# A change to a kernel

A Trainium2 kernel in Tile. Each change is traced through the code before it is run; then its result is given, and at the end why.

## The inputs

From the reference program:

~~~python
D_MODEL = 1024
BATCH = 1
SEQ = 512
DEPTH = 2
GRID_W = 64
CTX_LEN = 256
HEAD_DIM = 64
NA_HEADS = 8
NA_WIN_ROWS = 8
NA_WIN_COLS = 16
GQA_Q_HEADS = 8
GQA_KV_HEADS = 2
Q_BLOCK = 128
ROPE_THETA = 10000.0
ROPE_AXIS_DIM = HEAD_DIM // 2
NA_DIM = NA_HEADS * HEAD_DIM
GQA_Q_DIM = GQA_Q_HEADS * HEAD_DIM
GQA_KV_DIM = GQA_KV_HEADS * HEAD_DIM
ATT_SPLITS = (NA_DIM, 2 * NA_DIM, 3 * NA_DIM, 3 * NA_DIM + GQA_Q_DIM, 3 * NA_DIM + GQA_Q_DIM + GQA_KV_DIM)
ATT_IN = 3 * NA_DIM + GQA_Q_DIM + 2 * GQA_KV_DIM
RWKV_HEADS = 8
RWKV_HEAD = 64
RWKV_DIM = RWKV_HEADS * RWKV_HEAD
DECAY_LORA = 32
ICLR_LORA = 32
GATE_LORA = 96
RWKV_GN_EPS = 64e-5
RWKV_IN = 4 * RWKV_DIM
MLSTM_HEADS = 4
MLSTM_HEAD = 128
MLSTM_DIM = MLSTM_HEADS * MLSTM_HEAD
MLSTM_CHUNK = 64
MLSTM_IN = 4 * MLSTM_DIM + 4 * MLSTM_HEADS
REC_IN = RWKV_IN + MLSTM_IN
D_MIX = NA_DIM + GQA_Q_DIM
N_EXPERTS = 64
TOP_K = 6
EXPERT_FF = 256
SHARED_FF = 256
ROUTED_SCALE = 2.5
MOE_BLOCK = 128
N_REC_LAYERS = DEPTH // 2
~~~

The reference program's inputs, by name, type and shape:

~~~text
x: float32 [1, 512, 1024]
c: float32 [1, 1024]
ctx: float32 [1, 256, 1024]
c_ctx: float32 [1024]
ada_w: float32 [2, 1024, 6144]
ada_b: float32 [2, 6144]
ln_g: float32 [2, 2, 1024]
ln_b: float32 [2, 2, 1024]
mix_w_out: float32 [2, 1024, 1024]
att_w_in: float32 [1, 1024, 2304]
na_rpb: float32 [1, 8, 15, 31]
qk_gain: float32 [1, 2, 64]
rec_w_in: float32 [1, 1024, 4112]
rwkv_mu: float32 [1, 6, 512]
rwkv_w0: float32 [1, 2, 512]
rwkv_w1: float32 [1, 2, 512, 32]
rwkv_w2: float32 [1, 2, 32, 512]
rwkv_a0: float32 [1, 2, 512]
rwkv_a1: float32 [1, 2, 512, 32]
rwkv_a2: float32 [1, 2, 32, 512]
rwkv_g1: float32 [1, 512, 96]
rwkv_g2: float32 [1, 96, 512]
rwkv_kvec: float32 [1, 2, 512]
rwkv_rk: float32 [1, 8, 64]
rwkv_gn: float32 [1, 2, 512]
mlstm_gate_b: float32 [1, 4, 4]
mlstm_norm: float32 [1, 512]
moe_router: float32 [2, 1024, 64]
moe_bias: float32 [2, 64]
moe_w1: float32 [2, 64, 1024, 256]
moe_w3: float32 [2, 64, 1024, 256]
moe_w2: float32 [2, 64, 256, 1024]
shared_w1: float32 [2, 1024, 256]
shared_w3: float32 [2, 1024, 256]
shared_w2: float32 [2, 256, 1024]
~~~

## The kernel

This version passes the check below. Parts that the changes do not touch are left out, as marked.

~~~python
import math
from contextlib import ExitStack
import numpy as np
import concourse.bass as bass
import concourse.tile as tile
from concourse import mybir
F32 = mybir.dt.float32
F32R = mybir.dt.float32r
BF16 = mybir.dt.bfloat16
I32 = mybir.dt.int32
AF = mybir.ActivationFunctionType
OP = mybir.AluOpType
# ... lines 13 to 17 left out
NLAT = 512
NCTX = 256
NTOK = NLAT + NCTX
# ... lines 21 to 69 left out
    qb, kb = (0, 16, 48), (0, 8, 32)
# ... lines 71 to 174 left out
def weave(*parts):
    at = [[0, n, late[0] if late else 0.0, g] for g, n, *late in parts]
    while at:
        a = min(at, key=lambda a: a[2] + (1 - a[2]) * (a[0] + 0.5) / a[1])
        a[0] += 1
        if next(a[3], "end") == "end":
            at.remove(a)
class Kern:
# ... lines 183 to 195 left out
    def bank(self, shape=(128, 512), dtype=F32):
        return self.ps.tile(list(shape), dtype, name="pb", tag="pb", bufs=4)
# ... lines 198 to 225 left out
    def ada(self, layer, n, pool, bufs):
# ... lines 227 to 230 left out
        for a in range(2):
            for g in range(4):
                nc.tensor.matmul(p[32 * g:32 * g + 32], self.c32[:, 4 * a + g, :], w[:, 4 * a + g, :],
                                 start=a == 0, stop=a == 1, tile_position=(0, 32 * g))
# ... lines 235 to 240 left out
        nc.vector.tensor_tensor(out, pc, self.ada_b[:, layer, 2 * n:2 * n + 2, None].to_broadcast([128, 2, 2]),
# ... lines 242 to 246 left out
    def row(self, pool, cols, name, bufs=None):
        nc = self.nc
        out = pool.tile([128, D], F32, name=name, tag=name, bufs=bufs or 1)
        for h in range(2):
            p = self.bank()
            for q in range(4):
                nc.tensor.matmul(p[:, q * 128:(q + 1) * 128], cols[:, 4 * h + q:4 * h + q + 1].to_broadcast([128, 128]),
# ... lines 254 to 256 left out
    def attention(self, mT):
# ... lines 258 to 298 left out
        def stack_q(p, half):
            q = ap.tile([128, NTOK], F32R, name="qs", tag="qs", bufs=3)
            a, b = (HI, LO) if half == 0 else (LO, HI)
# ... lines 302 to 304 left out
        def stack_k(p, half, pool, bufs):
            k1 = pool.tile([128, NTOK], F32R, name="k1", tag="k1", bufs=bufs)
            k2 = pool.tile([128, NTOK], F32R, name="k2", tag="k2", bufs=bufs)
            a, b = (HI, LO) if half == 0 else (LO, HI)
# ... lines 309 to 327 left out
        def pv(po, pTs, v, cols, sums, pr):
# ... lines 329 to 331 left out
            for c in range(n):
                for s in range(2):
                    nc.tensor.matmul(po[s * 64:s * 64 + 64], v[c][:, cols[s]:cols[s] + 64], pTs[s][:, c, :],
                                     start=c == 0, stop=c == n - 1, tile_position=(0, 64 * s))
            for s in range(2):
                nc.tensor.matmul(pr[s * 64:s * 64 + 64], rs[:, s:s + 1].to_broadcast([128, 64]), self.k_ident,
                                 start=True, stop=True, tile_position=(0, 64 * s))
# ... lines 339 to 342 left out
        def ctx_queries(Q, K, v, cols, out):
            po, pR = self.bank((128, 256)), self.bank((128, 256))
            for b in range(2):
                qs = slice(NLAT + b * 128, NLAT + (b + 1) * 128)
                pTs, sums = [], small(2, "sum")
                for s in range(2):
# ... lines 349 to 353 left out
                    P = ap.tile([128, NTOK], F32, name="P", tag="P", bufs=3)
                    nc.scalar.activation(P[:, :256], S, AF.Exp, bias=nm, scale=0.125, accum_out=sums[:, s:s + 1])
                    pTs.append(transposed(P, 2))
                pv(po[:, b * 128:(b + 1) * 128], pTs, v, cols, sums, pR[:, b * 128:(b + 1) * 128])
            close_block(po, pR, out)
        bp = tc.alloc_tile_pool(name="gqa", bufs=1)
# ... lines 360 to 364 left out
        for a in range(2):
            nc.vector.tensor_tensor(rot[:, a, 0], rope[:, 0], gain[:, a, 0][:, None, :].to_broadcast([128, 4, 64]),
                                    op=OP.mult)
            nc.vector.tensor_tensor(rot[:, a, 1], rope[:, 1], gain[:, a, 1][:, None, :].to_broadcast([128, 4, 64]),
# ... lines 369 to 388 left out
        for t in range(6):
            n = qk[:, t]
            nc.vector.tensor_tensor(n, n, ss[:, t][:, :, None].to_broadcast([128, 10, 64]), op=OP.mult)
            for a, hs in ((0, slice(0, 8)), (1, slice(8, 10))):
                m = n[:, hs]
                w = [128, hs.stop - hs.start, 64]
                if t < 4:
# ... lines 396 to 398 left out
                    for e in range(2):
                        nc.gpsimd.tensor_tensor(t2[:, :, :, e], m2[:, :, :, 1 - e],
                                                rt[:, None, :, e].to_broadcast([128, w[1], 32]), op=OP.mult)
                    nc.vector.tensor_tensor(m, m, rot[:, a, 0, t][:, None, :].to_broadcast(w), op=OP.mult)
                    nc.vector.tensor_tensor(m, m, t2.rearrange("p h d e -> p h (d e)"), op=OP.add)
                else:
                    nc.vector.tensor_tensor(m, m, gain[:, a, 0][:, None, :].to_broadcast(w), op=OP.mult)
# ... lines 406 to 413 left out
        for g in range(4):
# ... lines 415 to 419 left out
            for b in range(4):
                pTs, sums = [], small(2, "sum")
                qs = slice(b * 128, (b + 1) * 128)
                for s in range(2):
# ... lines 424 to 429 left out
                    P = ap.tile([128, NTOK], F32, name="P", tag="P", bufs=3)
                    nc.scalar.activation(P, S, AF.Exp, bias=nm, scale=0.125, accum_out=sums[:, s:s + 1])
                    pTs.append(transposed(P, 6))
# ... lines 433 to 451 left out
        def vtiles(b):
            lat = {0: [va[:, 0], va[:, 1]], 1: [vs[:, 0], vs[:, 1]], 2: [vs[:, 1], vs[:, 2]],
                   3: [va[:, 2], va[:, 3]]}[b]
            return lat + [va[:, 4], va[:, 5]]
        for g in range(4):
# ... lines 457 to 469 left out
            for b in range(4):
                pTs, sums = [], small(2, "sum")
                qs = slice(b * 128, (b + 1) * 128)
                for s in range(2):
# ... lines 474 to 484 left out
                    P = ap.tile([128, NTOK], F32, name="P", tag="P", bufs=3)
                    ac = small(2, "ac")
                    nc.scalar.activation(P[:, 0:256], sl, AF.Exp, bias=nm, scale=1.0, accum_out=ac[:, 0:1])
                    nc.scalar.activation(P[:, 256:512], S[:, 256:512], AF.Exp, bias=nm, scale=0.125,
                                         accum_out=ac[:, 1:2])
                    nc.vector.tensor_tensor(sums[:, s:s + 1], ac[:, 0:1], ac[:, 1:2], op=OP.add)
                    pTs.append(transposed(P, 4))
# ... lines 492 to 508 left out
    def layer_tail(self, layer, mT, x_in, finish):
# ... lines 510 to 513 left out
        with ExitStack() as es:
# ... lines 515 to 530 left out
            rk = mo.tile([128, nt, NE], F32, name="rk")
            mask = mo.tile([128, nt, NE], BF16, name="mask")
            aux = mo.tile([128, nt, NE, 6], BF16, name="aux")
            nc.vector.tensor_copy(aux[:, :, :, 0:3], self.k_aux[:, :nt, None, :].to_broadcast([128, nt, NE, 3]))
# ... lines 535 to 735 left out
            for n, k in enumerate((0, 2)):
                nc.tensor.matmul(po[:, n], oc[:, k:k + 1].to_broadcast([128, 128]), self.k_ident, start=True, stop=True)
# ... lines 738 to 780 left out
        py = self.pair()
# ... lines 782 to 800 left out
    def scratch(self):
# ... lines 802 to 806 left out
        for n in range(2):
# ... lines 808 to 810 left out
            if n:
                nc.sync.dma_start(self.rows[n][NLAT:NTOK].rearrange("(a p) d -> p a d", p=128),
                                  z[:, None, :].to_broadcast([128, 2, D]))
            nc.sync.dma_start(self.acc[n].rearrange("(a p) d -> p a d", p=128),
                              z[:, None, :].to_broadcast([128, 7, D]))
        zp.release()
    def recurrent(self, x, new_mT):
        tc, nc, i = self.tc, self.nc, self.i
        with ExitStack() as es:
            bp = es.enter_context(tc.tile_pool(name="rec", bufs=1))
# ... lines 821 to 827 left out
            self.k_bsel = kc["bsel"]
# ... lines 829 to 832 left out
            self.c_kv, self.c_rk, self.c_gb = cols[:, 10:12], cols[:, 12], rc[:, 52:53]
# ... lines 834 to 838 left out
            R = {}
            R["r"] = bp.tile([128, 4, NLAT], F32, name="r")
            R["k"] = bp.tile([128, 4, NTOK], F32, name="k")
            R["v"] = bp.tile([128, 4, NTOK], F32, name="v")
            R["low"] = bp.tile([128, NTOK], F32, name="low")
            R["sg"] = bp.tile([96, NLAT], F32, name="sg")
            R["rn"] = bp.tile([128, 6, 8], F32, name="rn")
            nkv = bp.tile([128, 4], F32, name="nkv")
            nc.vector.tensor_scalar(nkv, self.c_kv[:, 0], -1.0, None, op0=OP.mult)
            with ExitStack() as es2:
                ml = es2.enter_context(tc.tile_pool(name="ml", bufs=1))
                with ExitStack() as es3:
                    M = self.rec_project(es3, x, ml, R, mu2)
# ... lines 852 to 856 left out
            self.rwkv(R, kv1, nkv, mT, Y)
        return mT
    def rec_project(self, es, x, ml, R, mu2):
# ... lines 860 to 923 left out
        for j in range(4):
            cur = shifted(12 + j, (CT, LT))
            for n in (3, 4, 5):
                z = tp.tile([128, NTOK], F32, name="z", tag="z", bufs=2)
                for sl in ((CT, LT) if n < 5 else (LT,)):
# ... lines 929 to 931 left out
                    else:
                        a = 64 * (n - 3)
                        for c0 in (0, 256, 512):
                            if sl.start <= c0 < sl.stop:
                                nc.tensor.matmul(pl[a:a + 64, c0:c0 + 256], lw[:, j, a:a + 64], z[:, c0:c0 + 256],
                                                 start=j == 0 and c0 != 256, stop=j == 3, tile_position=(0, a),
                                                 skip_group_check=True)
        nc.scalar.activation(R["low"][0:64], pl[0:64], AF.Tanh)
        nc.vector.tensor_copy(R["low"][64:128], pl[64:128])
        nc.scalar.activation(R["sg"], pg, AF.Sigmoid)
        ss = R["rn"]
        for j in range(4):
            cur = shifted(j, (LT,))
            mix(cur, 0, j, LT, R["r"][:, j])
        pss = self.bank((128, 6, 8))
        for j in range(4):
            cur = shifted(4 + j, (CT, LT))
            for sl in (CT, LT):
                mix(cur, 1, j, sl, R["k"][:, j, sl])
            sq = tp.tile([128, NTOK], F32, name="z", tag="z", bufs=2)
            nc.scalar.activation(sq, R["k"][:, j], AF.Square, scale=self.c_kv[:, 0, j:j + 1])
            for t in range(6):
                nc.tensor.matmul(pss[:, t, 2 * j:2 * j + 2], sq[:, t * 128:(t + 1) * 128], self.k_bsel,
# ... lines 955 to 958 left out
        for j in range(4):
            cur = shifted(8 + j, (CT, LT))
            for sl in (CT, LT):
                mix(cur, 2, j, sl, R["v"][:, j, sl])
# ... lines 963 to 972 left out
        for h in range(4):
            project(20 + h, lambda sl, p: self.copy(M["kT"][:, h, sl], p))
            for t0 in (0, 3):
                p = self.bank((128, 3, 128))
                for t in range(3):
                    nc.tensor.transpose(p[:, t], M["kT"][:, h, (t0 + t) * 128:(t0 + t + 1) * 128], self.k_ident)
                self.copy(M["kt"][:, t0:t0 + 3, h], p)
            vT = tp.tile([128, NTOK], F32, name="z", tag="z", bufs=2)
            project(24 + h, lambda sl, p: self.copy(vT[:, sl], p))
            for t0 in (0, 3):
                p = self.bank((128, 3, 128))
                for t in range(3):
                    nc.tensor.transpose(p[:, t], vT[:, (t0 + t) * 128:(t0 + t + 1) * 128], self.k_ident)
                self.copy(M["v"][:, t0:t0 + 3, h, 0:128], p)
# ... lines 987 to 992 left out
    def mlstm(self, tp, M):
# ... lines 994 to 1001 left out
        fr, lf, t0 = rows("fr"), rows("lf"), rows("t0")
        nc.vector.tensor_copy(fr, G[64:128])
        nc.scalar.activation(t0, fr, AF.Abs)
        nc.scalar.activation(t0, t0, AF.Exp, scale=-1.0)
        nc.scalar.activation(t0, t0, AF.Ln, bias=1.0, scale=1.0)
        nc.vector.scalar_tensor_tensor(lf, fr, 0.0, t0, op0=OP.min, op1=OP.subtract)
        reset = t0
# ... lines 1009 to 1036 left out
        ws, wi = rows("t0"), rows("b")
        nc.vector.tensor_tensor(c6(ws), c6(g), mend[:, :, None].to_broadcast([64, 6, 128]), op=OP.subtract)
        nc.scalar.activation(ws, ws, AF.Exp)
        nc.vector.tensor_tensor(c6(wi), mst[:, :, None].to_broadcast([64, 6, 128]), c6(Mx), op=OP.subtract)
# ... lines 1041 to 1050 left out
        for hd in range(8):
            r = 32 * (hd // 4) + hd % 4
            nc.tensor.matmul(pw[:, hd], self.k_ident[0:64, r:r + 1].to_broadcast([64, 128]), wc, start=True, stop=True)
# ... lines 1054 to 1057 left out
        for d in range(2):
            for h in range(4):
                r = 32 * d + h
                p = self.bank()
                nc.tensor.matmul(p, self.k_ident[0:64, r:r + 1].to_broadcast([64, 128]), Mx[:, NCTX:],
# ... lines 1063 to 1065 left out
        for n in range(6):
            for h in range(4):
                for d in range(2):
                    c, r, hd = order[d][n], 32 * d + h, 4 * d + h
                    if c >= 2:
                        lat = slice((c - 2) * 128, (c - 1) * 128)
                        e = tp.tile([128, 128], F32, name="me", tag="me", bufs=4)
                        nc.vector.scalar_tensor_tensor(e, nM[h, d][:, lat], C[:, 0, c, r:r + 1], neg[:, d],
# ... lines 1074 to 1076 left out
                        nc.tensor.matmul(ps, M["kT"][:, h, c * 128:(c + 1) * 128], M["qT"][:, h, lat],
# ... lines 1078 to 1081 left out
                        nc.tensor.matmul(pn[:, 1], M["qT"][:, h, lat], cn[h, d], start=True, stop=True)
# ... lines 1083 to 1087 left out
                        nc.vector.tensor_tensor(dn[:, 0:1], dn[:, 0:1], C[:, 3, c, r:r + 1], op=OP.max)
                        nc.vector.reciprocal(dn[:, 1:2], dn[:, 0:1])
                        hs = M["h"][:, c - 2, h]
                        if n <= 3:
                            nc.vector.tensor_scalar(hs, u[:, 0:128], dn[:, 1:2], None, op0=OP.mult)
                        else:
                            nc.vector.scalar_tensor_tensor(hs, u[:, 0:128], dn[:, 1:2], hs, op0=OP.mult, op1=OP.add)
                    if n == 5:
                        continue
                    wv = tp.tile([128, 129], F32, name="wv", tag="wv", bufs=4)
                    nc.scalar.activation(wv, M["v"][:, c, h], AF.Copy, scale=C[:, 1, c, r:r + 1])
                    pc = self.bank((128, 129))
                    nc.tensor.matmul(pc, M["kt"][:, c, h], wv, start=True, stop=True)
                    new = tp.tile([128, 129], F32, name="cn", tag=f"cn{h}{d}", bufs=2)
                    if n == 0:
                        nc.vector.tensor_copy(new, pc)
                    else:
                        nc.vector.scalar_tensor_tensor(new, cn[h, d], WC[:, hd, c:c + 1], pc, op0=OP.mult, op1=OP.add)
                    cn[h, d] = new
    def mlstm_out(self, tp, M, mT):
        nc = self.nc
        nr = tp.tile([128, 512], F32, name="nr")
        nc.sync.dma_start(nr, self.i["rec_norm"][0].partition_broadcast(128))
        H = M["h"]
        ss = tp.tile([128, 4, 4], F32, name="hs")
        for t in range(4):
            sq = tp.tile([128, 4, 128], F32, name="hq", tag="hq", bufs=2)
            nc.scalar.activation(sq, H[:, t], AF.Square)
            nc.vector.tensor_reduce(ss[:, t], sq, axis=AX.X, op=OP.add)
        nc.vector.tensor_scalar(ss, ss, 1.0 / 128, 1e-6, op0=OP.mult, op1=OP.add)
        nc.scalar.activation(ss, ss, AF.Sqrt)
        nc.vector.reciprocal(ss, ss)
        for t in range(4):
            nc.vector.tensor_tensor(H[:, t], H[:, t], ss[:, t, :, None].to_broadcast([128, 4, 128]), op=OP.mult)
            nc.gpsimd.tensor_tensor(H[:, t], H[:, t], nr.rearrange("p (h v) -> p h v", h=4), op=OP.mult)
            p = self.bank((128, 4, 128))
            for h in range(4):
                nc.tensor.transpose(p[:, h], H[:, t, h], self.k_ident)
            for h in range(4):
                dst = mT[:, 4 + h].rearrange("p (c r) -> p r c", r=8)[:, 2 * t:2 * t + 2]
                nc.vector.tensor_tensor(dst, p[:, h].rearrange("p (r c) -> p r c", r=2),
                                        M["so"][:, h, t * 128:(t + 1) * 128].rearrange("p (r c) -> p r c", r=2),
                                        op=OP.mult)
    def rwkv(self, R, kv1, nkv, mT, Y):
        tc, nc, i = self.tc, self.nc, self.i
        LAM = -math.exp(-0.5)
        mult, add = OP.mult, OP.add
        es = ExitStack()
        gp = es.enter_context(tc.tile_pool(name="rk", bufs=1))
        up = gp.tile([128, 512], F32, name="up")
        nc.sync.dma_start(up, i["rec_up"])
        g2 = gp.tile([96, 512], F32, name="g2")
        nc.sync.dma_start(g2, i["rec_g2"])
        gn = gp.tile([128, 2, 256], F32, name="gn")
        nc.sync.dma_start(gn, i["rec_gn"])
        reset = gp.tile([128, 512], F32, name="reset")
        nc.gpsimd.memset(reset, 1.0)
        nc.gpsimd.memset(reset[:, 0:512:64], 0.0)
        T0 = gp.tile([128, 2, 2, 8, 64], F32, name="T0")
        flatA = self.dr.tile([2 * 8 * 8192 + 4096], F32, name="dA")
        flatT = self.dr.tile([2 * 2 * 8 * 8192 + 4096], F32, name="dT")
        nc.gpsimd.memset(T0, 0.0)
        def square(f, n):
            return f[n * 65536:(n + 1) * 65536].rearrange("(m p t) -> p m t", m=8, p=128)
        def blocks(f, n, b):
            at = n * 65536 + b * 1040
            return f[at:at + 65536].rearrange("(m s t) -> m s t", m=16, s=64)[:, 0:16, 0:16]
        for o in range(2):
            nc.sync.dma_start(flatT[o * 131072:(o + 1) * 131072].rearrange("(n m p t) -> p n m t", n=2, m=8, p=128), T0[:, o])
        bon = gp.tile([128, 8, 4], F32, name="bon")
        order = (list(range(12)), [3, 2, 1, 0] + list(range(11, 3, -1)))
        half = (slice(0, 64), slice(64, 128))
        FA, FR = (half[0], half[1]), (half[1], half[0])
        def chunk0(g, d):
            return min(order[d][2 * g:2 * g + 2])
        def tmp(name, bufs=2, shape=(128, 4, 128)):
            return gp.tile(list(shape), F32, name=name, tag=name, bufs=bufs)
        def flat(v):
            return v.rearrange("p j t -> p (j t)")
        def par(v, s):
# ... lines 1168 to 1178 stand in the diff
                    rg = 64 * n + 32 * d
                    nc.tensor.matmul(p[:, n, j], up[rg:rg + 32, j * 128:(j + 1) * 128],
                                     R["low"][rg:rg + 32, t0:t0 + 128], start=True, stop=True,
                                     tile_position=(rg, 0))
            yield
            for n, (dst, bias) in enumerate(((sw, self.c_w0), (aa, self.c_a0))):
                for j in range(4):
                    nc.scalar.activation(dst[:, j], p[:, n, j], AF.Sigmoid, bias=bias[:, d, j:j + 1], scale=1.0)
            yield
            c = tmp("c", 1)
            rev = slice(None, None, 1 - 2 * d)
            seq = lambda v: flat(v)[:, rev]
            nc.vector.tensor_tensor_scan(out=seq(c), data0=reset, data1=seq(sw), initial=0.0, op0=mult, op1=add)
            ends = c[:, :, 63 * (1 - d):128:64]
            E1, E2, E3 = sw, tmp("E2", 1), None
            nc.gpsimd.tensor_tensor(E1, c, sw, op=OP.subtract)
            nc.scalar.activation(E1, E1, AF.Exp, scale=LAM)
            nc.scalar.activation(E2, c, AF.Exp, scale=-LAM)
            PL = tmp(f"PL{d}", 2, (128, 4, 2))
            nc.scalar.activation(PL, ends, AF.Exp, scale=LAM)
            if lat:
                E3 = tmp("E3", 1)
                nc.scalar.activation(E3, c, AF.Exp, scale=LAM)
            yield
            kk = tmp("kk", 1)
            nc.gpsimd.tensor_tensor(kk, R["k"][:, :, ts], nkv[:, :, None].to_broadcast([128, 4, 128]), op=mult)
            p = self.bank((128, 4, 128))
            for j in range(4):
                for s in range(2):
                    nc.tensor.matmul(p[half[s], j], R["rn"][:, t0 // 128, 2 * j + s:2 * j + s + 1].to_broadcast([128, 64]),
                                     self.k_ident, start=True, stop=True, tile_position=(0, 64 * s))
# ... lines 1210 to 1217 stand in the diff
                dst = par(ST[half[s]], s)
                nc.vector.tensor_tensor(dst[:, :, :, FA[s]], cj(E1, s), cj(kk, s), op=mult)
                if lat:
                    nc.gpsimd.tensor_tensor(dst[:, :, :, FR[s]], cj(E3, s), cj(R["r"][:, :, ls], s), op=mult)
            yield
            bb, ke = aa, tmp("ke", 1)
            for j in range(4):
                nc.scalar.activation(ke[:, j], aa[:, j], AF.Identity, bias=kv1[:, j:j + 1],
                                     scale=self.c_kv[:, 1, j:j + 1])
            nc.scalar.mul(bb, aa, -1.0)
            nc.gpsimd.tensor_tensor(bb, kk, bb, op=mult)
            nc.vector.tensor_tensor(ke, R["k"][:, :, ts], ke, op=mult)
            yield
            for s in range(2):
# ... lines 1232 to 1237 stand in the diff
                for j in range(4):
                    for s in range(2):
                        nc.tensor.matmul(p[:, s, j, cs[s]], BK[half[s], j, q], ST[half[s], q, 2 * j + s, cs[s]],
                                         start=True, stop=True, tile_position=(64 * s, 0))
                yield
                for s in range(2):
                    b, k = half[s], half[1 - s]
                    nc.scalar.copy(Aab[b, q], p[b, s, :, FA[s]])
                    mask = self.k_both[k, d, cs[s]]
                    nc.vector.tensor_tensor(par(ST[k], s)[:, q, :, cs[s]], p[k, s, :, cs[s]],
                                            mask[:, None].to_broadcast([64, 4, mask.shape[-1]]), op=mult)
                    if lat:
                        nc.scalar.copy(Arb[b, q], p[b, s, :, FR[s]])
                yield
            nc.sync.dma_start(square(flatA, d), Aab.rearrange("p c j t -> p (c j) t"))
            if lat:
                A8 = Arb.rearrange("p c j t -> p (c j) t")
                nc.gpsimd.tensor_tensor(A8, A8, self.k_incl[:, d, None].to_broadcast([128, 8, 64]), op=mult)
            A8 = Aab.rearrange("p c j t -> p (c j) t")
            nc.gpsimd.tensor_tensor(A8, A8, self.k_far[:, d, None].to_broadcast([128, 8, 64]), op=mult)
            nc.vector.tensor_tensor(BK, BK, PL[:, :, :, None].to_broadcast([128, 4, 2, 128]), op=mult)
            yield
            for q in range(2):
                p = self.bank((128, 4, 128))
                for j in range(4):
# ... lines 1263 to 1285 stand in the diff
                for n in range(4):
                    nc.sync.dma_start(Ab[64 * d + 16 * n:64 * d + 16 * n + 16], blocks(flatA, d, n))
            As = tmp("As", 1, (128, 16, 16))
            nc.vector.tensor_copy(As[0:64], Ab[0:64].rearrange("p s t -> p t s"))
            nc.vector.tensor_copy(As[64:128], Ab[64:128])
            Tb = tmp("Tb", 1, (128, 2, 16, 16))
            T = Tb[:, 0]
            nc.vector.memset(T, 0.0)
            nc.vector.memset(T.rearrange("p a b -> p (a b)")[:, 0:256:17], 1.0)
            for n in range(1, 16):
                pr = tmp("pr", 1, (128, 15, 16))[:, :n, :n]
                nc.vector.tensor_tensor(pr, T[:, 0:n, 0:n].rearrange("p m c -> p c m"),
                                        As[:, n, 0:n][:, None, :].to_broadcast([128, n, n]), op=mult)
                nc.vector.tensor_reduce(T[:, n, 0:n], pr, axis=AX.X, op=add)
                if n % 4 == 0:
                    yield
            nc.vector.tensor_copy(Tb[:, 1], T.rearrange("p a b -> p b a"))
            for d in range(2):
                for o in range(2):
                    for n in range(4):
                        nc.sync.dma_start(blocks(flatT, 2 * o + d, n), Tb[64 * d + 16 * n:64 * d + 16 * n + 16, o ^ d])
                for o in range(2):
                    nc.sync.dma_start(T0[:, o, d], square(flatT, 2 * o + d))
        def merge(g, d, P):
            Nm = P["A"].rearrange("p c j t -> p (c j) t")
            def prod(l, r):
                p = self.bank((128, 8, 64))
                for m in range(8):
                    for s in range(2):
                        nc.tensor.matmul(p[half[s], m], l[half[s], m], r[half[s], m], start=True, stop=True,
                                         tile_position=(64 * s, 64 * s))
                return p
            Q, W1, W2 = tmp("Q", 1, (128, 8, 64)), tmp("W1", 1, (128, 8, 64)), tmp("W2", 1, (128, 8, 64))
            nc.scalar.copy(Q, prod(Nm, T0[:, 0, d]))
            yield
            nc.vector.tensor_tensor(W1, prod(Q, T0[:, 1, d]), T0[:, 1, d], op=add)
            yield
            nc.scalar.copy(W2, prod(Q, W1))
            yield
            P["TT"] = TT = tmp(f"TT{d}", 2, (128, 8, 64))
            nc.vector.tensor_tensor(TT, prod(Q, W2), W1, op=add)
        state = [None, None]
        def vpar(V, s):
            return V.rearrange("p (j e) v -> p j e v", e=2)[:, :, s]
        def values(n, d):
            c = order[d][n]
            V = tmp(f"V{d}", 2, (128, 8, 64))
            p = self.bank((128, 4, 128))
            for j in range(4):
                nc.tensor.transpose(p[0:64, j], R["v"][:, j, 64 * c:64 * c + 64], self.k_ident)
            for s in range(2):
                self.copy(vpar(V, s)[half[1 - s]], p[0:64, :, half[s]])
            return V
        Vn = [None, None]
        def step(n, d, P, Pn):
            c = order[d][n]
            q = c - chunk0(n // 2, d)
            lat = c >= 4
            if n == 0:
                Vn[d] = values(n, d)
                for s in range(2):
                    nc.gpsimd.memset(vpar(Vn[d], s)[half[s]], 0.0)
            V = Vn[d]
            if n < 11:
                Vn[d] = values(n + 1, d)
            ST, BT, TT = P["ST"], P["BT"], P["TT"]
            px = self.bank((128, 8, 64))
            for h in range(8):
                s = h % 2
                if lat:
                    nc.tensor.matmul(px[:, h], ST[:, q, h], V[:, h], start=h == 0, stop=False, skip_group_check=True)
                else:
                    nc.tensor.matmul(px[half[s], h], ST[:, q, h, FA[s]], V[:, h], start=True, stop=True,
                                     tile_position=(0, 64 * s))
            yield
            pxp = px.rearrange("p (j e) v -> p j e v", e=2)
            X = tmp(f"X{d}", 1, (128, 4, 64))
            for s in range(2):
                self.copy(X[half[s]], pxp[half[s], :, s])
            pu = self.bank((128, 4, 64))
            for j in range(4):
                for s in range(2):
                    nc.tensor.matmul(pu[half[s], j], TT[half[s], 4 * q + j], X[half[s], j], start=True, stop=True,
                                     tile_position=(64 * s, 64 * s))
            yield
            for s in range(2):
                self.copy(vpar(V, s)[half[s]], pu[half[s]])
            if n < 11:
                ps = self.bank((128, 4, 64))
                for j in range(4):
                    for s in range(2):
                        nc.tensor.matmul(ps[half[s], j], BT[:, q, j, half[s]], V[:, 2 * j + s], start=True, stop=True,
                                         tile_position=(0, 64 * s))
                yield
                S = tmp(f"S{d}", 1, (128, 4, 64))
                if n == 0:
                    nc.vector.tensor_copy(S, ps)
                else:
                    nc.vector.tensor_tensor(S, state[d], ps, op=add)
                cn = order[d][n + 1]
                for s in range(2):
                    self.copy(vpar(Vn[d], s)[half[s]], S[half[s]])
                qn = cn - chunk0((n + 1) // 2, d)
                PS = tmp(f"PS{d}", 2, (128, 4, 64))
                nc.vector.tensor_tensor(PS, S, Pn["PL"][:, :, qn:qn + 1].to_broadcast([128, 4, 64]), op=mult)
                state[d] = PS
                yield
            if lat:
                for j in range(4):
                    for s in range(2):
                        nc.tensor.matmul(px[half[1 - s], 2 * j + s], P["R"][half[s], q, j], V[half[s], 2 * j + s],
                                         start=False, stop=True, tile_position=(64 * s, 64 * (1 - s)),
                                         skip_group_check=True)
                y = Y[:, c - 4]
                for s in range(2):
                    o = half[1 - s]
                    if n <= 7:
                        self.copy(y[o], pxp[o, :, s])
                    else:
                        nc.vector.tensor_tensor(y[o], y[o], pxp[o, :, s], op=add)
                yield
            if n >= 8:
                yield from out(c - 4, V)
        def out(c, V):
            y = Y[:, c]
            lt = slice(64 * c, 64 * c + 64)
            b4 = lambda v: v[:, :, None].to_broadcast([128, 4, 64])
            gr = gn.rearrange("p a (j v) -> p a j v", j=4)
            pg = self.bank((128, 256))
            for s in range(2):
                o = half[1 - s]
                nc.tensor.matmul(pg[o], R["sg"][:, lt], g2[:, 256 * s:256 * s + 256], start=True, stop=True,
                                 tile_position=(0, 64 * (1 - s)))
            st = tmp("st", 2, (128, 4, 4))
            mu, var = st[:, 0], st[:, 1]
            nc.vector.tensor_reduce(mu, y, axis=AX.X, op=add)
            nc.vector.tensor_scalar(mu, mu, 1.0 / 64, None, op0=mult)
            nc.vector.tensor_tensor(y, y, b4(mu), op=OP.subtract)
            yield
            sq = tmp("sq", 1, (128, 4, 64))
            nc.gpsimd.tensor_tensor(sq, y, y, op=mult)
            nc.vector.tensor_reduce(var, sq, axis=AX.X, op=add)
            nc.vector.tensor_scalar(var, var, 1.0 / 64, 64e-5, op0=mult, op1=add)
            nc.scalar.activation(var, var, AF.Sqrt)
            nc.vector.reciprocal(var, var)
            yield
            nc.vector.tensor_tensor(y, y, b4(var), op=mult)
            nc.gpsimd.tensor_tensor(y, y, gr[:, 0], op=mult)
            nc.gpsimd.tensor_tensor(y, y, gr[:, 1], op=add)
            for s in range(2):
                o = half[1 - s]
                nc.vector.tensor_tensor(sq[o], vpar(V, s)[o], bon[o, c, :, None].to_broadcast([64, 4, 64]), op=mult)
            yield
            nc.vector.tensor_tensor(y, y, sq, op=add)
            nc.vector.tensor_tensor(y, y, pg.rearrange("p (j v) -> p j v", j=4), op=mult)
            for s in range(2):
                o = half[1 - s]
                pt = self.bank((128, 2, 64))
                for k in range(2):
                    nc.tensor.transpose(pt[:, k], y[o, 2 * k:2 * k + 2].rearrange("p j v -> p (j v)"),
                                        self.k_ident[o, o])
                self.copy(mT[:, 2 * s:2 * s + 2].rearrange("p k (c r) -> p k r c", r=8)[:, :, c], pt)
            yield
        P = {(g, d): {} for g in range(8) for d in range(2)}
        def run(g, d):
            for n in (2 * g, 2 * g + 1):
                yield from step(n, d, P[g, d], P[(n + 1) // 2, d])
        def then(*parts):
            for p in parts:
# ... lines 1455 to 1470 stand in the diff
    with ExitStack() as es:
        k = Kern(tc, ins, out, es)
        k.big = es.enter_context(tc.tile_pool(name="big", bufs=1))
        k.silu_c()
        k.scratch()
        xs = k.dr.tile([NLAT, D], F32, name="xs")
        mT = k.big.tile([128, KT, NTOK], F32, name="mT", tag="big")
        k.attention(mT)
        def rows_of(src):
            def x_in(pool, t, c):
                x = pool.tile([128, 256], F32, name="x_in", tag="x_in", bufs=2)
                nc.sync.dma_start(x, src[t * 128:(t + 1) * 128, c])
                return x
            return x_in
        def keep(t, x):
            if t < 4:
                nc.sync.dma_start(xs[t * 128:(t + 1) * 128], x)
        x = k.layer_tail(0, mT, rows_of(ins["x_tok"]), keep)
        def new_mT():
            b = k.big.tile([128, 6144], F32, name="mT", tag="big")
            return (b[:, :4096].rearrange("p (a b) -> p a b", a=KT),
                    b[:, 4096:].rearrange("p (a b c) -> p a b c", a=8, b=4))
        mT = k.recurrent(x, new_mT)
        grid = out[0].rearrange("(r c) d -> c r d", c=64)
        def store(t, x):
            nc.sync.dma_start(grid[16 * t:16 * t + 16], x)
        k.layer_tail(1, mT, rows_of(xs), store)
def kernel(**inputs):
    import concourse.bacc as _bacc
    from concourse.bass_utils import run_bass_kernel_spmd as _run
    nc = _bacc.Bacc("TRN2", target_bir_lowering=False, num_devices=1)
    arrays, args = {}, {}
    for name, a in layouts(inputs).items():
        arrays[f"in_{name}_dram"] = a
        args[name] = nc.dram_tensor(f"in_{name}_dram", a.shape, mybir.dt.from_np(a.dtype), kind="ExternalInput").ap()
    out = nc.dram_tensor("out_0_dram", (1, NLAT, D), F32, kind="ExternalOutput").ap()
    with tile.TileContext(nc) as tc:
        body(tc, args, out)
    r = _run(nc, [arrays], core_ids=[0])
    return r.results[0]["out_0_dram"]
~~~

## The check

Each version is built for the chip and then run in the instruction-level simulator with its race detector on. The run must end, and the outputs must be finite and agree with the reference within bounds. A version can fail by a data race, a semaphore race, a deadlock, NaN or inf, wrong values, a read of memory that it has not written, or a refusal by the build. The simulator fills memory that was never written with NaN and refuses most reads of bytes that still belong to an earlier tile. Tile gives a tile its slot at its first write; tiles of one tag take their slots in the order in which the code first writes them, while other ready work may be reordered; a deadlock over slots is found when the kernel is built.

## Change 1, to the kernel above

~~~diff
--- before.py
+++ after.py
@@ -1168,11 +1168,9 @@
             return v.rearrange("p c (j e) t -> p c j e t", e=2)[:, :, :, s]
         def prep(g, d, P):
             lat = g >= 2
-            Aab = tmp("Aab", 4, (128, 2, 4, 64))
-            Arb = tmp("Arb", 4, (128, 2, 4, 64)) if lat else None
             t0 = 64 * chunk0(g, d)
             ts, ls = slice(t0, t0 + 128), slice(t0 - NCTX, t0 - NCTX + 128)
-            sw, aa = tmp("sw", 2), tmp("aa", 2)
+            sw, aa = tmp("sw", 1), tmp("aa", 1)
             p = self.pair((128, 2, 4, 128))
             for j in range(4):
                 for n in range(2):
@@ -1210,8 +1208,7 @@
             nc.vector.tensor_tensor(kk, kk, p, op=mult)
             yield
             ST = tmp(f"ST{d}", 2, (128, 2, 8, 128))
-            BK = tmp("BK", 1, (128, 4, 2, 128))
-            BT = tmp(f"BT{d}", 2, (128, 2, 4, 128))
+            BK = tmp("BK", 2, (128, 4, 2, 128))
             cj = lambda v, s: v[half[s]].rearrange("p j (c t) -> p c j t", c=2)
             jc = lambda v, s: v[half[s]].rearrange("p j (c t) -> p j c t", c=2)
             for s in range(2):
@@ -1232,6 +1229,30 @@
                 nc.vector.tensor_tensor(BK[half[s], :, :, FR[s]], jc(ke, s), jc(E2, s), op=mult)
                 nc.vector.tensor_tensor(BK[half[s], :, :, FA[s]], jc(bb, s), jc(E2, s), op=mult)
             yield
+            if lat:
+                q2 = tmp("E3", 1)
+                nc.gpsimd.tensor_tensor(q2, ke, R["r"][:, :, ls], op=mult)
+                nc.gpsimd.tensor_tensor(q2, q2, self.c_rk[:, :, None].to_broadcast([128, 4, 128]), op=mult)
+                yield
+                pb = self.bank((128, 2, 4))
+                for q in range(2):
+                    for j in range(4):
+                        for s in range(2):
+                            nc.tensor.matmul(pb[half[1 - s], q, j:j + 1], q2[:, j, 64 * q:64 * q + 64],
+                                             self.k_bsel[:, s:s + 1], start=True, stop=True,
+                                             tile_position=(0, 64 * (1 - s)))
+                cb = t0 // 64 - 4
+                if g <= 3:
+                    nc.vector.tensor_copy(bon[:, cb:cb + 2], pb)
+                else:
+                    nc.vector.tensor_tensor(bon[:, cb:cb + 2], bon[:, cb:cb + 2], pb, op=add)
+            P.update(ST=ST, BK=BK, PL=PL)
+        def pairs(g, d, P):
+            lat = g >= 2
+            ST, BK, PL = P["ST"], P["BK"], P["PL"]
+            Aab = tmp("Aab", 4, (128, 2, 4, 64))
+            Arb = tmp("Arb", 4, (128, 2, 4, 64)) if lat else None
+            BT = tmp(f"BT{d}", 2, (128, 2, 4, 128))
             cs = [slice(0, 128) if lat else FA[s] for s in range(2)]
             for q in range(2):
                 p = self.pair((128, 2, 4, 128))
@@ -1263,23 +1284,7 @@
                     nc.tensor.transpose(p[:, j], BK[:, j, q], self.k_ident)
                 nc.scalar.copy(BT[:, q], p)
                 yield
-            if lat:
-                q2 = tmp("E3", 1)
-                nc.gpsimd.tensor_tensor(q2, ke, R["r"][:, :, ls], op=mult)
-                nc.gpsimd.tensor_tensor(q2, q2, self.c_rk[:, :, None].to_broadcast([128, 4, 128]), op=mult)
-                pb = self.bank((128, 2, 4))
-                for q in range(2):
-                    for j in range(4):
-                        for s in range(2):
-                            nc.tensor.matmul(pb[half[1 - s], q, j:j + 1], q2[:, j, 64 * q:64 * q + 64],
-                                             self.k_bsel[:, s:s + 1], start=True, stop=True,
-                                             tile_position=(0, 64 * (1 - s)))
-                cb = t0 // 64 - 4
-                if g <= 3:
-                    nc.vector.tensor_copy(bon[:, cb:cb + 2], pb)
-                else:
-                    nc.vector.tensor_tensor(bon[:, cb:cb + 2], bon[:, cb:cb + 2], pb, op=add)
-            P.update(ST=ST, BT=BT, PL=PL, A=Aab, R=Arb)
+            P.update(BT=BT, A=Aab, R=Arb)
         def invert(g):
             Ab = tmp("Ab", 1, (128, 16, 16))
             for d in range(2):
@@ -1455,16 +1460,18 @@
                 yield from p
         def part(f, g, d, n, late=0.0):
             return (f(g, d, P[g, d]), n, late) if g < 6 else (iter(()), 1, 0)
-        weave(part(prep, 0, 0, 14))
-        weave(part(prep, 0, 1, 14))
-        weave((invert(0), 5, 0.2), part(prep, 1, 0, 14))
-        weave(part(prep, 1, 1, 14), (then(merge(0, 0, P[0, 0]), run(0, 0)), 13, 0.4), part(merge, 0, 1, 4, 0.7))
+        weave(part(prep, 0, 0, 8))
+        weave(part(pairs, 0, 0, 7), part(prep, 0, 1, 8))
+        weave(part(pairs, 0, 1, 7), part(prep, 1, 0, 8))
+        weave((invert(0), 5, 0.2), part(pairs, 1, 0, 7), part(prep, 1, 1, 8))
+        weave(part(pairs, 1, 1, 7), part(prep, 2, 0, 8), (then(merge(0, 0, P[0, 0]), run(0, 0)), 13, 0.4),
+              part(merge, 0, 1, 4, 0.7))
         for g in range(6):
-            weave((run(g, 1), 12 + 8 * (g >= 4), 0.0), part(prep, g + 2, 0, 14),
+            weave((run(g, 1), 12 + 8 * (g >= 4), 0.0), part(pairs, g + 2, 0, 7), part(prep, g + 2, 1, 8),
                   *([(invert(g + 1), 5, 0.3)] if g < 5 else []))
             if g < 5:
-                weave(part(prep, g + 2, 1, 14), (then(merge(g + 1, 0, P[g + 1, 0]), run(g + 1, 0)), 15, 0.4),
-                      part(merge, g + 1, 1, 4, 0.7))
+                weave(part(pairs, g + 2, 1, 7), part(prep, g + 3, 0, 8),
+                      (then(merge(g + 1, 0, P[g + 1, 0]), run(g + 1, 0)), 15, 0.4), part(merge, g + 1, 1, 4, 0.7))
         es.close()
 def body(tc, ins, out):
     nc = tc.nc
~~~

### Trace

1. The hunks in order.
 - `prep` head: the `Aab` and `Arb` tiles leave; tags `sw` and `aa` go from 2 buffers to 1.
 - Tile block: `BK` goes from 1 to 2 buffers; `BT` leaves.
 - After the `BK` writes: the bonus block (`q2` in tag `E3`, bank `pb`, `bon`) moves in with an extra `yield`. `prep` ends with `P.update(ST=ST, BK=BK, PL=PL)`, and `pairs` begins, creating `Aab`, `Arb` and `BT`.
 - Tail: the old bonus block is removed; `P.update(BT=BT, A=Aab, R=Arb)`.
 - Schedule: `pairs` of one direction is woven with `prep` of the next, and `prep(g + 3, 0)` joins the weave that holds `run(g + 1, 0)`.

2. Names and space. `pairs` uses `ST`, `BK`, `PL`, `Aab`, `Arb`, `BT`, `lat`, `cs`, `d`, all set there or outer. `ke`, `ls`, `t0` stay in `prep`. `BK` adds 4*2*128*4 = 4096 bytes; `sw` and `aa` each drop 4*128*4 = 2048. The net is 0.

3. Are the keys present when read? `pairs(g,d)` always sits in the weave after `prep(g,d)`. `run(0,0)` needs `BT` from `pairs(0,0)`, two weaves earlier or more, and step 1 needs `P[1,0]["PL"]`, from a finished weave. `run(g,1)` at step 2g+1 reads `P[g+1,1]["PL"]`: for g=0 `prep(1,1)` is before the loop, for g=3 `prep(4,1)` ran in loop 2. At n=11 `Pn` is not touched. Every key exists.

4. Does `ST0` with 2 buffers carry three groups? In the weave before the loop, `ST0[0]` and `ST0[1]` hold both slots and `prep(2,0)` writes `ST0[2]` at segment 4, key 4.5/8 = 0.5625. `run(0,0)` still reads `ST0[0]` in step 1, printed later. So the first write of `ST0[2]` must wait for `px` matmuls that come later in the code. A cycle exists only if those matmuls need something behind the blocked write.

5. What lies behind it? `E3` is read into `ST`, so it stays held; `q2 = tmp("E3", 1)` waits for it; the first write of `pb` waits for `q2`; and every later tile of tag `pb` is first written after that bank. If any `px`, `pu` or `ps` bank of `run(0,0)` up to its last `ST` read followed that bank, the circle would close.

6. Positions. Lattice `prep` has eight yields: projections, sigmoids, scan, `kk`, `ST`, `ke`/`bb`, `BK`, `q2`. The bonus matmuls are thus segment 8, key 8.5/8 = 1.0625. `then(merge, run(0,0))` has 3 + 8 yields, 12 segments, last key 0.4 + 0.6*11.5/13 = 0.931. `merge(0,1)` ends at 0.7 + 0.3*3.5/4 = 0.9625. All banks of `run(0,0)` precede the bonus bank. The extra `yield` and the count 8 put it last, and the circle stays open here.

7. Second weave in the loop. `prep(g+3,0)` exists for g = 0, 1, 2. At g=0 `run(1,0)` is context again, 12 segments; at g=1 and 2 `run(2,0)`, `run(3,0)` have 5 yields a step: 3 + 10 + 1 = 14 segments, last key 0.4 + 0.6*13.5/15 = 0.94, below 1.0625. For g=4 the run has 20 segments and reaches 1.18, but `part` returns an empty iterator for group 7. No bank of a live run is behind a blocked one.

8. First weave in the loop: `ST1[g]`, `ST1[g+1]` and the new `ST1[g+2]`. For g up to 3, `run(g,1)` has at most 11 segments with n=12: last key 10.5/12 = 0.875. The bonus bank again comes at 1.0625. For g=4, 5 no `prep` runs.

9. `PL` with 2 buffers: `PL0[g+3]` is first written at key 0.3125 and waits for `PL0[g+1]`, last read by step 2g+2 in `run(g+1,0)`. Behind it sits tile `c`, not needed again until the next `prep`. The `kk` bank at 0.4375 does not read `PL` or `ST`; its consumer needs the former `kk`, released by an earlier weave's `prep`. No wait leads back.

10. Do `sw` and `aa` with one buffer close a circle through `pair`? `prep(g+3,0)` fills a pair tile whose readers need `sw` of `prep(g+2,1)`, freed by its `ST1[g+2]` writes, which wait for `run(g,1)`, wholly in the previous weave. `aa` is freed by `BK` writes, also earlier. Later `pair` tiles of `pairs(g+2,1)` may be delayed, but the work they wait on is older. It drains.

11. `BK`: writes of `prep(g+3,0)` take the slot of `BK[g+2,0]`, last read by transposes in the previous weave; `BK[g+2,1]` has the other slot. `BT0[g+2]` needs `BT0[g]`, read by `run(g,0)`, earlier; `BT1[g+2]` follows `run(g,1)`. `Aab` and `Arb` with 4 slots reuse those of group g after its merge and run.

12. Is `flatA` overwritten before `invert` reads it? In a loop's first weave, `invert(g+1)` loads all blocks in its segment 0, key 0.3 + 0.7*0.1 = 0.37. `pairs(g+2,0)` stores `square(flatA, 0)` at segment 4, key 4.5/7 = 0.643. Before the loop, `invert(0)` loads at 0.28 and `pairs(1,0)` stores at 0.643. The d=1 store is in the following weave. The code order makes the store a write after read on a tracked tile, and Tile adds the wait.

13. Values. `q2` still reads `ke` after its multiply by `R["k"]`, and `ke` is not written later. `BK` is scaled by `PL` only after the pair matmuls, as before. `bon`: cb=4 is copied by `prep(3,1)` and added by `prep(4,0)`; cb=2 is copied by `prep(3,0)`, added by `prep(4,1)`; cb=6 by (2,1) then (5,0); cb=0 by (2,0) then (5,1). Order holds, and `out` reads from n=8, after both halves.

14. Engines: moved multiplies on GpSimd read SBUF only; `pb` is read by VectorE. The Trainium skill's PSUM page says GpSimd cannot access PSUM, and no moved line asks that. The bonus matmuls each write one bank with complete groups, so no accumulation is split.

15. Weighing. The riskiest access is the first write of `ST0[g+3]` ahead of the reads of `ST0[g+1]`; it would deadlock through `q2` and `pb`, but the bonus bank's key of 1.0625 lies after the last run segment at 0.94. It rests on ready work passing a blocked write. The forecast is a pass, with a slot deadlock as the remaining risk.

Verdict before the run: it passes the check (chance of passing: 77 in 100).

### Result

The version passed the check.

## Why change 1 passed

A near version was refused by the build:

~~~text
ValueError: Not enough space for pool "rk" with 144.3125 kb per partition, max_allocated=0 in MemoryType.SB. There was 139.625 kb per partition left
  Pool allocated at kernel.py:1136
  line 1517, in kernel: body(tc, args, out)
  line 1480, in body: with ExitStack() as es:
~~~

From that version to this one (the hunks that bear on the fault; one other is left out):

~~~diff
--- before.py
+++ after.py
@@ -1171,5 +1171,5 @@
             t0 = 64 * chunk0(g, d)
             ts, ls = slice(t0, t0 + 128), slice(t0 - NCTX, t0 - NCTX + 128)
-            sw, aa = tmp("sw", 2), tmp("aa", 2)
+            sw, aa = tmp("sw", 1), tmp("aa", 1)
             p = self.pair((128, 2, 4, 128))
             for j in range(4):
@@ -1230,14 +1230,25 @@
                 nc.vector.tensor_tensor(BK[half[s], :, :, FA[s]], jc(bb, s), jc(E2, s), op=mult)
             yield
-            q2 = None
             if lat:
-                q2 = tmp("q2", 1)
+                q2 = tmp("E3", 1)
                 nc.gpsimd.tensor_tensor(q2, ke, R["r"][:, :, ls], op=mult)
                 nc.gpsimd.tensor_tensor(q2, q2, self.c_rk[:, :, None].to_broadcast([128, 4, 128]), op=mult)
-            P.update(ST=ST, BK=BK, PL=PL, q2=q2)
+                yield
+                pb = self.bank((128, 2, 4))
+                for q in range(2):
+                    for j in range(4):
+                        for s in range(2):
+                            nc.tensor.matmul(pb[half[1 - s], q, j:j + 1], q2[:, j, 64 * q:64 * q + 64],
+                                             self.k_bsel[:, s:s + 1], start=True, stop=True,
+                                             tile_position=(0, 64 * (1 - s)))
+                cb = t0 // 64 - 4
+                if g <= 3:
+                    nc.vector.tensor_copy(bon[:, cb:cb + 2], pb)
+                else:
+                    nc.vector.tensor_tensor(bon[:, cb:cb + 2], bon[:, cb:cb + 2], pb, op=add)
+            P.update(ST=ST, BK=BK, PL=PL)
         def pairs(g, d, P):
             lat = g >= 2
-            t0 = 64 * chunk0(g, d)
-            ST, BK, PL, q2 = P["ST"], P["BK"], P["PL"], P["q2"]
+            ST, BK, PL = P["ST"], P["BK"], P["PL"]
             Aab = tmp("Aab", 4, (128, 2, 4, 64))
             Arb = tmp("Arb", 4, (128, 2, 4, 64)) if lat else None
~~~

The easiest place to break is the space of pool "rk". Splitting `prep` makes `BK` live into the next weave, so `BK = tmp("BK", 2, (128, 4, 2, 128))` costs 4096 more bytes per partition. `sw, aa = tmp("sw", 1), tmp("aa", 1)` gives back 2 × 2048, and `q2 = tmp("E3", 1)` adds no tag. The net growth is 0.

The near version asked for 144.3125 kb with 139.625 left, 4.6875 too many. It had second buffers for `sw` and `aa` and a tag "q2" of its own: 3 × 2 KiB. Without these 6 KiB the pool is 138.3125, leaving 1.3125. Either change alone (4 or 2 KiB) is not run; by the sum, the q2 saving alone would still be over, and the 4 KiB saving alone would be over by 0.6875.

The smaller set is safe in lifetime, because no weave holds two `prep` parts. `sw` and `aa` are last read by the `ST` and `BK` writes of their own `prep`. `q2` is now read by the `pb` matmuls inside `prep`, so it no longer crosses into `pairs`.

Slot order also holds. `ST0[g+3]` waits for `run(g+1, 0)`, but the `pb` bank behind it comes at key 8.5/8 = 1.0625, after the last live segment of that run (at most 0.94). The limit comes from the message, the byte counts from the code.

The trace in hindsight. The forecast was right. Step 2 decided the space question: +4096 and −2 × 2048 give 0, which the near version's message bears out. Steps 5 to 8 decided the slot question; the keys 0.5625, 0.931, 0.9625, 0.94, 0.875 and 1.0625 recount correctly. So do the segment counts 12, 14 and 20, the `bon` chunks of step 13, and the `flatA` keys 0.37, 0.28 and 0.643 of step 12.



The build's success settles the doubt left in step 15 about a slot deadlock for this schedule. No step rested on left-out lines for its finding. The pass does not show behaviour on a chip.

To carry over. When a generator is split so that a tile lives into the next weave, add up the pool in bytes with every buffer added or dropped, and check that each tag cut to one buffer is last read before the next part that writes it.
